# A change to a kernel

A Trainium2 kernel in raw Bass. Each change is traced through the code before it is run; then its result is given, and at the end why.

## The inputs

From the reference program:

~~~python
D_MODEL = 1024
BATCH = 1
SEQ = 256
DEPTH = 2
PLE_DIM = 256
N_EVEN = (DEPTH + 1) // 2
N_ODD = DEPTH // 2
DA_HEADS = 4
DA_HEAD_DIM = 64
DA_V_DIM = 2 * DA_HEAD_DIM
DA_QK_WIDTH = DA_HEADS * 2 * DA_HEAD_DIM
DA_WIDTH = DA_HEADS * DA_V_DIM
ROPE_THETA = 500000.0
ROT_DIM = DA_HEAD_DIM // 4
Q_BLOCK = 128
SC_WIDTH = 512
SC_WIDTH_CONV = 3
EVEN_IN_WIDTH = 3 * DA_QK_WIDTH // 2 * 2 // 2 * 0 + DA_QK_WIDTH * 2 + DA_WIDTH + 3 * SC_WIDTH
GM_WIDTH = D_MODEL
GM_GROUPS = 8
GM_GROUP_CH = GM_WIDTH // GM_GROUPS
GM_CHUNK = 128
D_FF = 2816
N_EXPERTS = 8
TOP_K = 2
MOE_BLOCK = 256
RMS_EPS = 1e-6
LN_EPS = 1e-5
HEAD_DIM = 64
D_MIX = D_MODEL
N_MIXERS = 4
N_GROUP_HEADS = D_MIX // (N_MIXERS * HEAD_DIM)
QB = 128
NEG = -1e30
TINY = 1e-30
BIG = 1e9
SWA_HEADS = N_GROUP_HEADS
SWA_KV_HEADS = 2
SWA_WINDOW = 128
MLA_HEADS = N_GROUP_HEADS
MLA_Q_RANK = 3 * D_MODEL // 16
MLA_KV_RANK = D_MODEL // 8
MLA_NOPE = 64
MLA_ROPE = 32
MLA_V = 64
ROPE_THETA_2 = 10000.0
NSA_CMP_LEN = 32
def setup_inputs(seed=0):
    out = dict(first_inputs(seed))
    for name, value in second_inputs(seed + 1).items():
        if name != "x":
            out[name + "_2"] = value
    return out
def setup_inputs(seed=0):
    import zlib
    import numpy as np
    out = dict(_drawn_inputs(seed))
    spreads = {}
    factors = {'ln_ple': 3.44,
     'c_ln_b': 4.944,
     'norm_mix_g_2': 8.0,
     'norm_mlp_g_2': 4.542,
     'b_ada_2': 2.674,
     'swa_sinks_2': 28.112,
     'mla_q_norm_g_2': 8.0,
     'mla_kv_norm_g_2': 8.0,
     'nsa_cmp_pos_k_2': 8.0,
     'nsa_cmp_pos_v_2': 31.15,
     'nsa_cmp_k_w1_2': 4.334,
     'nsa_cmp_k_w2_2': 4.198,
     'final_norm_g_2': 8.293}
    for name, (base, spread) in spreads.items():
        noise = np.random.default_rng([zlib.crc32(name.encode()), seed]).standard_normal(out[name].shape)
        drawn = base * np.exp(spread * noise) if base else spread * noise
        out[name] = jnp.asarray(drawn.astype(out[name].dtype))
    for name, factor in factors.items():
        out[name] = (out[name] * factor).astype(out[name].dtype)
    return out
~~~

## The kernel

This version passes the check below. Parts that the changes do not touch are left out, as marked.

~~~python
import math
from contextlib import ExitStack
import numpy as np
import concourse.bass as bass
from concourse import mybir
F32 = mybir.dt.float32
F32R = mybir.dt.float32r
I32 = mybir.dt.int32
U32 = mybir.dt.uint32
ALU = mybir.AluOpType
ACT = mybir.ActivationFunctionType
AX = mybir.AxisListType
P = 128
D = 1024
S = 256
KT = D // P
QB = S // P
BANK = 512
# ... lines 19 to 21 left out
PAIRS = 3
MOE_PAIRS = 4
F1 = 2816
NE = 8
J1 = F1 // 256
# ... lines 27 to 43 left out
W_FFN0 = W_OUT0 + 4
W_PLE0 = W_FFN0 + 3 * J1
W_CIN = W_PLE0 + 5
W_COUT = W_CIN + 8
W_MOE = W_COUT + 4
W_PLE1 = W_MOE + 3 * J1 * NE
W_BLK = W_PLE1 + 5
# ... lines 51 to 54 left out
def buffers_of_halves():
    moe = range(2 * W_MOE, 2 * W_PLE1)
    buffer = [(m - moe.start) % MOE_PAIRS if m in moe else m % PAIRS for m in range(2 * SLOTS)]
    held, before = {}, []
# ... lines 59 to 61 left out
    return buffer, before
BUFFER, BEFORE = buffers_of_halves()
def reach(done):
    m = done
    while m < 2 * SLOTS and BEFORE[m] < done:
# ... lines 67 to 72 stand in the diff
    return W_MOE + (3 * s + 4 if s < STEPS - 1 else 3 * s + 2)
def slots_by_expert():
    out = []
    for e in range(NE):
        for j in range(J1 + 1):
            s = e * J1 + j
            out += [up_slot(s), up_slot(s) + 1] if j < J1 else []
# ... lines 80 to 83 left out
for _n, _w in [("gain", 80), ("subln", 1), ("conv", 12), ("invf", 1), ("bs", 8), ("router", 64),
               ("iota", 8), ("c", 8), ("bada", 64), ("mlag", 6), ("pos", 64), ("nsac", 2 * NCMP), ("ident", P),
               ("cmpw2", 2 * 192), ("before", P), ("slot", 2 * P), ("rot0", P), ("rotm", P), ("cosm", S), ("sinm", S),
               ("alibi", 2 * S), ("causal", 2 * S), ("window", 2 * S), ("ple", 4 * S)]:
# ... lines 88 to 103 left out
def build(nc, a, out):
    stream, consts, pos, lam_in, ln_rows, w_s, sinks, bada_rows, fin_row, x_in = (
        a[n] for n in ("stream", "consts", "pos", "lam", "ln_rows", "w_s", "sinks", "bada_rows", "fin_row", "x"))
    with ExitStack() as ctx:
        def sb(name, shape, dt=F32):
            return ctx.enter_context(nc.sbuf_tensor(name, shape, dt))
        def sem(name):
            return ctx.enter_context(nc.semaphore(name))
        ps = ctx.enter_context(nc.psum_tensor("ps", [P, 8, BANK], F32))
# ... lines 113 to 117 left out
        h_hi = sb("h_hi", [P, 2, BANK], F32R)
        h_lo = sb("h_lo", [P, 2, BANK], F32R)
        resid = sb("resid", [P, QB, D])
        xT = sb("xT", [P, KT, S])
        rows = sb("rows", [P, QB, D])
        ff = sb("ff", [P, 3, BANK])
# ... lines 124 to 153 left out
        def col(name, a=0, n=None):
            lo, hi = COLS[name]
            return con[:, lo + a:(lo + a + n if n is not None else hi)]
        ident = col("ident")
# ... lines 158 to 177 left out
        blk_hi, blk_lo = (v[:, :, :].rearrange("p q n -> p (q n)")[:, 0:512]
                          .rearrange("p (v l n) -> p v l n", v=2, n=16) for v in (h_hi, h_lo))
# ... lines 180 to 196 left out
        def bank(b, n=1):
# ... lines 198 to 214 left out
        rowsT_ready = sem("rowsT_ready")
        gained = sem("gained")
# ... lines 217 to 234 left out
        mixed_ready = sem("mixed_ready")
        mixed_kept = sem("mixed_kept")
        heads_ready = sem("heads_ready")
        catT_ready = sem("catT_ready")
# ... lines 239 to 244 stand in the diff
        act_ready = sem("act_ready")
        hid_ready = sem("hid_ready")
        ple_gated = sem("ple_gated")
        gelu_done = sem("gelu_done")
# ... lines 249 to 257 left out
        class Pass:
            def __init__(self, name, chunk, landed, hi_ready, lo_ready, done, first_slot):
                self.chunk, self.landed, self.first = chunk, landed, first_slot
                self.hi_ready, self.lo_ready, self.done = hi_ready, lo_ready, done
# ... lines 262 to 301 left out
        EH = 2 * 3 * J1
# ... lines 303 to 313 left out
        def _(sp):
# ... lines 315 to 318 left out
            moe1 = (W_MOE + 3 * J1 * NE) // RING
# ... lines 320 to 339 left out
            sp.dma_start(out.rearrange("(b p) n -> p b n", p=P), rows[:, :, :]).then_inc(out_done, 16)
            sp.wait_ge(out_done, 16)
        @block.tensor
        def _(pe):
# ... lines 344 to 346 left out
            def product(out_, lhs, rhs, start, stop):
                pe.matmul(out_, lhs[0], rhs[0], start=start, stop=False)
                pe.matmul(out_, lhs[0], rhs[1], start=False, stop=False)
                return pe.matmul(out_, lhs[1], rhs[0], start=False, stop=stop)
            unsplit = [0]
            def rowsT(k):
                for n in range(4):
                    h, t = n // 2, n % 2
                    if n < 2:
                        pe.wait_ge(rows_scaled, QB * (k + (k >= 6)) + t + 1)
                    for i in range(4):
                        f = slice((4 * h + i) * P, (4 * h + i + 1) * P)
                        last = pe.transpose(ps[:, 4 + n, i * P:(i + 1) * P], rows[:, t, f], ident)
                    last.then_inc(rowsT_ready, 1)
                if k == 4:
                    return
                pe.wait_ge(normed, 4 * (k - (k > 4)) + 2)
                unsplit[0] = 4 * (k - (k > 4)) + 4
# ... lines 365 to 373 left out
                                   (x_hi[:, k, :], x_lo[:, k, :]), k == 0, k == KT - 1)
                last.then_inc(half_done, 1)
            def tiles(n0, count, job0, fresh, first=0):
                for s in range(first, count):
                    if s >= 4 or not fresh:
# ... lines 379 to 398 stand in the diff
                        w = half_slot(2 * n0 + k // 2, 2)
                    for t in range(QB):
                        last = product(ps[:, 4 + t, :], [v[:, k, t * P:(t + 1) * P] for v in (x_hi, x_lo)],
                                       [v[:, k % 2, :] for v in w], k == 0, k == KT - 1)
                    if k % 2:
                        last.then_inc(half_done, 1)
            def cat_transpose(tiles_):
                for t in range(QB):
                    for half in range(tiles_ // 4):
                        for i in range(4):
                            f = 4 * half + i
                            last = pe.transpose(ps[:, 4 + 2 * t + half, i * P:(i + 1) * P],
                                                rows[:, t, f * P:(f + 1) * P], ident)
                        last.then_inc(catT_ready, 1)
            def attention(layer):
                groups = attention_groups(layer)
                base = GROUP_BASE[0 if layer is None else layer + 1]
# ... lines 416 to 501 left out
            def down(n, j, ready, first, final):
                pe.wait_ge(hid_ready, ready(j))
                for kk in range(2):
                    row_tile(2 * n + kk, [v[:, j % 2, kk * S:(kk + 1) * S] for v in (h_hi, h_lo)], 4,
                             first and kk == 0, final and kk == 1, branch=True)
            def swiglu(n0):
# ... lines 508 to 510 left out
                for j in range(J1 + 1):
                    if j < J1:
                        up(n, [2 * (j % 2), 2 * (j % 2) + 1], j, ready)
                        n += 2
                    if j >= 1:
                        down(n, j - 1, ready, j == 1, j == J1)
# ... lines 517 to 519 left out
            rowsT(0)
# ... lines 521 to 525 left out
            for t in range(8):
                last = pe.matmul(ps[:, 4 + t // 2, (t % 2) * S:(t % 2 + 1) * S], col("rot0"), zqk[:, t, :],
# ... lines 528 to 535 left out
            pe.wait_ge(heads_ready, 1)
            cat_transpose(4)
            pe.wait_ge(catT_kept, 2)
            pe.wait_ge(conv_ready, 1)
            row_product(W_OUT0, 4, branch=True)
# ... lines 541 to 551 stand in the diff
            row_product(W_CIN + 4, 4)
            pe.wait_ge(ws_masked, 1)
            for t in range(QB):
                pe.wait_ge(vn_ready, t + 1)
                for half in range(2):
                    for i in range(4):
                        g = 4 * half + i
                        last = pe.matmul(ps[:, 2 * t + half, i * P:(i + 1) * P], ws[:, g, :],
# ... lines 560 to 564 left out
            row_product(W_COUT, 4, branch=True)
            rowsT(4)
            pe.wait_ge(gained, 20)
            for t in range(QB):
                for k in range(KT):
                    last = pe.matmul(ps[:, 0, t * 8:(t + 1) * 8], xT[:, k, t * P:(t + 1) * P],
                                     col("router", k * 8, 8), start=k == 0, stop=k == KT - 1)
            last.then_inc(logits_ready, 1)
            pe.wait_ge(member_ready, 1)
            pe.matmul(ps[:, 1, 0:8], col("before"), member[:, 0, :], start=True, stop=True)
            pe.matmul(ps[:, 1, 8:16], col("before"), member[:, 1, :], start=True, stop=False)
# ... lines 576 to 579 left out
            def gather(w, ready):
                pe.wait_ge(w.sel_ready, ready)
                for half_ in range(2):
                    for i in range(4):
                        f = 4 * half_ + i
                        for t in range(QB):
                            last = pe.matmul(ps[:, 6 + half_, i * P:(i + 1) * P], rows[:, t, f * P:(f + 1) * P],
# ... lines 587 to 601 left out
            def moe_down(s):
                e, j = s // J1, s % J1
# ... lines 604 to 606 left out
                for kk in range(2):
                    w = half_slot(2 * down_slot(s) + kk, 1)
                    for h in range(2):
                        last = product(ps[:, 4 + h, :], [v[:, s % 2, kk * P:(kk + 1) * P] for v in (h_hi, h_lo)],
                                       [v[:, 0, h * BANK:(h + 1) * BANK] for v in w],
                                       j == 0 and kk == 0, j == J1 - 1 and kk == 1)
                    last.then_inc(half_done, 1)
            def moe_scatter(e, t):
# ... lines 615 to 620 left out
                for h in range(2):
                    last = pe.matmul(ps[:, 6 + h, :], selT[:, t, :], y_rows[:, h * BANK:(h + 1) * BANK],
                                     start=True, stop=True)
                last.then_inc(moe.scattered, 1)
            def moe_step(s):
                e, j = s // J1, s % J1
# ... lines 627 to 653 left out
            def expert(w, turn_, x):
# ... lines 655 to 660 left out
                def up(i, b, k0):
                    for h in range(2):
# ... lines 663 to 667 left out
                        last.then_inc(w.done, 1)
                def turn(j):
                    pe.wait_ge(w.hid_ready, e(J1, j + 1))
# ... lines 671 to 674 left out
                def down(i, j):
                    pe.wait_ge(w.hidT_lo, e(J1, j + 1))
                    for kk in range(2):
                        m = weights(2 * i + kk, 1)
                        for h in range(2):
                            last = product(ps[:, 4 + h, :], [v[:, j % 2, kk * P:(kk + 1) * P] for v in (h_hi, h_lo)],
                                           [v[:, 0, h * BANK:(h + 1) * BANK] for v in m],
                                           j == 0 and kk == 0, j == J1 - 1 and kk == 1)
                        last.then_inc(w.done, 1)
                n = 0
                for j in range(J1 + 1):
                    if j < J1:
# ... lines 687 to 695 left out
                    if j < J1:
# ... lines 697 to 704 left out
                for t in range(QB):
                    for h in range(2):
                        last = pe.matmul(ps[:, (4, 2)[t] + h, :], selT[:, t, :], y_rows[:, h * BANK:(h + 1) * BANK],
# ... lines 708 to 711 left out
                moe_step(s)
            moe_turn(STEPS - 1)
            moe_down(STEPS - 1)
            pe.wait_ge(moe.y_kept, 2 * NE)
            for t in range(QB):
# ... lines 717 to 723 stand in the diff
                pe.wait_ge(c_split, l + 1)
                pe.wait_ge(resid_ready, 6 + 3 * l)
                for part in range(6):
                    if part == 2:
                        pe.wait_ge(resid_ready, 7 + 2 * l)
                    if part >= 4:
                        pe.wait_ge(ada_taken, 8 * l + 2 * (part - 3))
                    for k in range(KT):
                        row_tile(2 * (n0 + B_ADA) + KT * part + k, (c_hi[:, k, :], c_lo[:, k, :]),
                                 2 * (part % 4), k == 0, k == KT - 1, blocks=1)
                rowsT(6 + 2 * l)
# ... lines 735 to 769 left out
                for which in range(2):
                    if which == 1:
                        pe.wait_ge(mlaheads_kept, l + 1)
                        for h in range(4):
                            pe.matmul(ps[:, 2 + h // 2, (h % 2) * S:(h % 2 + 1) * S], col("rotm"), qm[:, h, :],
                                      start=True, stop=True)
                        last = pe.matmul(ps[:, 1, 0:S], col("rotm"), zT[:, T_KPE, :], start=True, stop=True)
# ... lines 777 to 785 left out
                pe.matmul(ps[:, 7, 32:32 + NCMP], col("cmpw2", 192 * l, P), hidc[:, 0, 0:NCMP], start=True, stop=True)
                pe.matmul(ps[0:NCMP, 7, 64:128], hidc[:, 1, 0:NCMP], col("cmpw2", 192 * l + P, 64), start=True, stop=True)\
# ... lines 788 to 794 left out
                row_product(n0 + B_OUT, 4, branch=True)
                rowsT(7 + 2 * l)
                step0 = J1 + l * J2
# ... lines 798 to 808 left out
        def _(dve):
            steps = [0]
            def link(ins):
                steps[0] += 1
                ins.then_inc(dve_step, 1)
                dve.wait_ge(dve_step, steps[0])
            split_at, split_end = [0], [2 * W_PLE1]
            def split_to(m_end):
                for m in range(split_at[0], min(m_end, split_end[0])):
                    dve.wait_ge(hi_ready, m + 1)
                    a = m % 2 * HALF
                    hi, lo = half_buffer(m)
                    dve.tensor_tensor(lo, ring[:, m // 2 % RING, a:a + HALF], hi.bitcast(F32), ALU.subtract)\
                        .then_inc(lo_ready, 1)
                    split_at[0] = m + 1
            def slots_done(n):
                split_to(reach(2 * n))
                dve.wait_ge(half_done, 2 * n)
            def split(hi, lo, src):
                link(dve.tensor_copy(hi, src))
                return dve.tensor_tensor(lo, src, hi.bitcast(F32), ALU.subtract)
            roots = [0]
            def root(src, n, scale, eps):
                dve.tensor_scalar(stat[:, 0:n], src, scale, eps, ALU.mult, ALU.add).then_inc(root_asked, 1)
# ... lines 833 to 845 left out
            ahead = [0]
            def norm(k, gain, shift=None, splits=True):
                norm_rows()
                split_to(ahead[0])
                def lo(b):
# ... lines 851 to 853 left out
                    dve.tensor_tensor(x_lo[at], xT[at], x_hi[at].bitcast(F32), ALU.subtract).then_inc(normed, 1)
                for b in range(4):
                    h, t = b // 2, b % 2
                    dve.wait_ge(rowsT_ready, 4 * k + b + 1)
                    src = ps[:, 4 + b, :].rearrange("p (f s) -> p f s", f=4)
# ... lines 859 to 863 left out
                    ins.then_inc(gained, 1)
# ... lines 865 to 871 left out
            def add_branch(end, gate=None):
# ... lines 873 to 875 left out
                for t in range(QB):
# ... lines 877 to 880 left out
                    src = bank(4 + 2 * t, 2)
                    if gate is not None:
                        link(dve.tensor_tensor(rows[:, t, :], src, gate, ALU.mult))
                        src = rows[:, t, :]
                    ins = dve.tensor_tensor(resid[:, t, :], resid[:, t, :], src, ALU.add)
                ins.then_inc(resid_ready, 1)
            def attention(layer, meanwhile=None):
                groups = attention_groups(layer)
                base = GROUP_BASE[0 if layer is None else layer + 1]
                def soften(i):
# ... lines 891 to 893 left out
                    src = bank(2 * (g % 2), 2).rearrange("p (u k) -> p u k", u=4)[:, :, 0:kw]
# ... lines 895 to 919 left out
                def finish(i):
# ... lines 921 to 927 left out
                    src = ps[:, 6 + g % 2, 0:4 * w].rearrange("p (u n) -> p u n", u=4)
# ... lines 929 to 937 left out
                    if kind.startswith("nsa"):
                        b = "csw".index(kind[3])
                        if (kind, qb) == ("nsac", 0):
                            dve.wait_ge(gates_ready, layer + 1)
# ... lines 942 to 966 left out
            def hidden(j, ready, done, paired):
# ... lines 968 to 977 left out
                split(h_hi[:, p, :], h_lo[:, p, :], ff[:, 2, :]).then_inc(hid_ready, 1)
                hids[0] += 1
            def keep_cat(count, before, gain=None):
                for n in range(count):
# ... lines 982 to 984 left out
                    src = ps[:, 4 + 2 * t + h, :].rearrange("p (f s) -> p f s", f=4)
# ... lines 986 to 992 left out
            def split_c():
                link(dve.tensor_copy(c_hi[:, :, :], bc(csilu[:, :], P)))
                dve.tensor_tensor(c_lo[:, :, :], bc(csilu[:, :], P), c_hi[:, :, :].bitcast(F32), ALU.subtract)\
# ... lines 996 to 998 left out
            split_to(PAIRS)
            dve.wait_ge(resid_in, 16)
            norm(0, gain(0))
            split_to(PAIRS + 1)
            dve.wait_ge(params_in, 16 * 4)
            link(dve.tensor_copy(ang, posi[:, :]))
            link(dve.tensor_scalar(ang, ang, col("invf"), None, ALU.mult))
# ... lines 1006 to 1008 left out
            split_to(PAIRS + 2)
# ... lines 1010 to 1019 left out
            split_to(PAIRS + 4)
            for i in range(2):
                link(dve.tensor_tensor_reduce(out=rows[:, 0, 0:64], in0=lamv[:, 128 * i:128 * i + 64],
# ... lines 1023 to 1025 left out
            split_to(2 * W_BCH + PAIRS)
            dve.wait_ge(lam_exp, 1)
            link(dve.tensor_tensor(lam[:, 0:1], lam[:, 3:4], lam[:, 2:3], ALU.subtract))
# ... lines 1029 to 1031 left out
            link(dve.tensor_scalar(sub8[:, :], col("subln"), 1.0 - LAMBDA_INIT, None, ALU.mult))
            split_to(2 * (W_BCH + 1) + PAIRS)
# ... lines 1034 to 1037 left out
            rtmp = rows[:, :, :].rearrange("p b (t s) -> p (b t) s", s=S)
            link(dve.tensor_tensor(rtmp, rot, rep(sin0, 8), ALU.mult))
            split_to(2 * (W_BCH + 1) + PAIRS + 1)
            link(dve.tensor_tensor(zqk, zqk, rep(cos0, 8), ALU.mult))
            split_to(2 * (W_BCH + 1) + PAIRS + 2)
            dve.tensor_tensor(zqk, zqk, rtmp, ALU.add).then_inc(roped, 1)
            split_to(2 * W_V + PAIRS)
# ... lines 1045 to 1047 left out
            for i in range(4):
                ins = dve.tensor_scalar(zh[:, i, :], zc[:, i, :], col("conv", 3 * i + 2, 1), None, ALU.mult)
            link(ins)
            for tap in (1, 0):
                lag = 2 - tap
                for i in range(4):
                    ins = dve.scalar_tensor_tensor(out=zh[:, i, lag:S], in0=zc[:, i, 0:S - lag],
                                                   scalar=col("conv", 3 * i + tap, 1), in1=zh[:, i, lag:S],
# ... lines 1056 to 1058 left out
            slots_done(W_OUT0)
            def keep_conv():
                split(x_hi[:, 4:8, :], x_lo[:, 4:8, :], zh).then_inc(conv_ready, 1)
            attention(None, keep_conv)
            heads = rows[:, :, 0:512].rearrange("p b (h n) -> p b h n", h=4)
# ... lines 1064 to 1073 left out
            keep_cat(2, 0, sub8[:, 0:1])
            dve.wait_ge(csilu_ready, 1)
            split_c()
            add_branch(W_OUT0 + 4)
            dve.wait_ge(resid_ready, 1)
# ... lines 1079 to 1101 stand in the diff
            norm(3, gain(3))
            slots_done(W_COUT)
            for t in range(QB):
                dve.wait_ge(gelu_done, 4 + 2 * t + 2)
                for half in range(2):
                    ins = dve.bn_stats(bn[:, t, half, :], v_rows[:, t, half * BANK:(half + 1) * BANK])
# ... lines 1108 to 1112 left out
            for t in range(QB):
                link(dve.tensor_scalar(v_rows[:, t, :], v_rows[:, t, :], mv[:, t, 0:1], stat[:, t:t + 1],
                                       ALU.subtract, ALU.mult))
                link(dve.tensor_tensor(v_rows[:, t, :], v_rows[:, t, :], ln_g, ALU.mult))
                dve.tensor_tensor(v_rows[:, t, :], v_rows[:, t, :], ln_b, ALU.add).then_inc(vn_ready, 1)
            for t in range(QB):
                for half in range(2):
                    dve.wait_ge(spatial_ready, 2 * t + half + 1)
                    for i in range(4):
                        g = 4 * half + i
                        ins = dve.scalar_tensor_tensor(out=rows[:, t, g * P:(g + 1) * P],
                                                       in0=ps[:, 2 * t + half, i * P:(i + 1) * P],
                                                       scalar=col("bs", g, 1), in1=u_rows[:, t, g * P:(g + 1) * P],
# ... lines 1126 to 1133 left out
            for t in range(QB):
# ... lines 1135 to 1137 left out
                ins = dve.tensor_tensor(route[:, t, 1, 0:1], top[:, t, 1:2], top[:, t, 0:1], ALU.subtract)
# ... lines 1139 to 1146 left out
            for t in range(QB):
                for n in range(2):
                    ins = dve.tensor_scalar(route[:, t, 2 + n, :], col("iota"), route[:, t, 0, n:n + 1],
# ... lines 1150 to 1169 left out
            def select(w, n):
                rank = col("slot", w.chunk * P, P)
# ... lines 1172 to 1177 left out
            def take(w, counts, c0=0):
# ... lines 1179 to 1183 left out
                for h in range(2):
                    dve.wait_ge(w.gathered_hi, counts[h])
                    f = slice(4 * h, 4 * h + 4)
                    dve.tensor_tensor(x_lo[:, f, c0:c0 + P], xT[:, f, 0:P], x_hi[:, f, c0:c0 + P].bitcast(F32),
                                      ALU.subtract).then_inc(w.gathered_lo, 1)
            def moe_lo(s):
                dve.wait_ge(moe.hidT_hi, s + 1)
                c = 256 * (s % 2)
                dve.tensor_tensor(h_lo[:, s % 2, 0:256], ps[:, 2, c:c + 256], h_hi[:, s % 2, 0:256].bitcast(F32),
                                  ALU.subtract).then_inc(moe.hidT_lo, 1)
# ... lines 1194 to 1196 left out
            def moe_step(s):
                e, j = s // J1, s % J1
                n = up_slot(s)
                if s >= 1:
                    split_to(reach(2 * (n + 1)))
                    moe_lo(s - 1)
                split_to(reach(2 * (n + 2)))
# ... lines 1204 to 1220 left out
            def expert(w, turn, x, at):
                def e(per, plus):
                    return turn * (2 * per) + (x * per + plus)
                def ahead(halves):
                    for m in range(at[0], min(x * EH + halves + PAIRS, BODY)):
                        dve.wait_ge(w.hi_ready, turn * BODY + (2 * w.first + m + 1))
                        a = m % 2 * HALF
                        dve.tensor_tensor(w_lo[:, m % PAIRS, :], ring[:, m // 2 % RING, a:a + HALF],
                                          w_hi[:, m % PAIRS, :].bitcast(F32), ALU.subtract).then_inc(w.lo_ready, 1)
                        at[0] = m + 1
                def lo(j):
                    dve.wait_ge(w.hidT_hi, e(J1, j + 1))
                    c = 256 * (j % 2)
                    dve.tensor_tensor(h_lo[:, j % 2, 0:256], ps[:, 2, c:c + 256], h_hi[:, j % 2, 0:256].bitcast(F32),
                                      ALU.subtract).then_inc(w.hidT_lo, 1)
                for j in range(J1):
                    if j >= 1:
                        ahead(2 * swiglu_up(j))
                        lo(j - 1)
                    ahead(2 * (swiglu_up(j) + 1))
                    dve.wait_ge(w.act_ready, e(J1, j + 1))
# ... lines 1242 to 1246 left out
                ahead(EH - 2)
                lo(J1 - 1)
                ahead(EH)
# ... lines 1250 to 1253 left out
                ins.then_inc(w.merged, 1)
                dve.wait_ge(w.merged, e(1, 2))
            select(moe, 0)
            take(moe, [1, 2])
            for s in range(STEPS):
# ... lines 1259 to 1275 stand in the diff
            norm_rows()
            dve.wait_ge(rows_scaled, 14)
            dve.wait_ge(fin_in, 16)
            for t in range(QB):
                ins = dve.tensor_tensor(resid[:, t, :], rows[:, t, :], ln_g, ALU.mult)
# ... lines 1281 to 1284 left out
            for l in range(2):
                n0 = W_BLK + l * B_ALL
                for part in range(4):
                    slots_done(n0 + B_ADA + 4 * (part + 1))
# ... lines 1289 to 1298 left out
                link(dve.tensor_tensor(ada[:, :], ada[:, :], col("bada", 32 * l, 32), ALU.add))
# ... lines 1300 to 1303 left out
                slots_done(n0 + B_IN)
# ... lines 1305 to 1310 left out
                split_to(2 * (n0 + B_IN + 3) + PAIRS)
# ... lines 1312 to 1314 left out
                split_to(2 * (n0 + B_IN + LATENT_SLOTS) + PAIRS)
# ... lines 1316 to 1320 left out
                split_to(2 * (n0 + B_IN + LATENT_SLOTS) + PAIRS + 1)
                dve.wait_ge(latroot_ready, l + 1)
                link(dve.reciprocal(flat0[:, 2 * S:4 * S], lat))
                for t, r, g in ((T_CKV, 2, 0), (T_CQ, 3, 1), (T_CQ + 1, 3, 2)):
                    ins = dve.scalar_tensor_tensor(out=zT[:, t, :], in0=zT[:, t, :], scalar=col("mlag", 3 * l + g, 1),
                                                   in1=flat0[:, r * S:(r + 1) * S], op0=ALU.mult, op1=ALU.mult)
                link(ins)
                split_to(2 * (n0 + B_IN + LATENT_SLOTS) + PAIRS + 3)
                split(lat_hi, lat_lo, zT[:, T_CKV:T_CKV + 3, :]).then_inc(latent_ready, 1)
                split_to(2 * (n0 + B_IN + LATENT_SLOTS) + PAIRS + 5)
                dve.memset(blk[:, :, :, NCMP:16], 0.0)
                for which in range(2):
                    for par in range(2):
                        z = zT[64 * par:64 * par + 64, T_KC + which, :].rearrange("p (n l) -> p l n", l=16)
                        for hi in range(2):
                            ins = dve.tensor_tensor(
                                blk[64 * par:64 * par + 64, which, 8 * hi:8 * hi + 8, 0:NCMP],
                                z[:, par:16:2, hi:hi + NCMP],
                                bc(col("pos", 32 * l + 16 * which + 8 * hi, 8)[64 * par:64 * par + 64], NCMP), ALU.add)
                link(ins)
                split(blk_hi, blk_lo, blk).then_inc(cmpblk_ready, 1)
                split_to(2 * (n0 + B_CMP + 1) + PAIRS)
                dve.wait_ge(mlarot_ready, l + 1)
                cm, sm = col("cosm"), col("sinm")
# ... lines 1345 to 1353 left out
                split_to(2 * (n0 + B_OUT) + PAIRS)
# ... lines 1355 to 1376 left out
        def _(act):
            steps = [0]
            def link(ins):
                steps[0] += 1
                ins.then_inc(act_step, 1)
                act.wait_ge(act_step, steps[0])
            split_at, split_end = [0], [2 * W_PLE1]
            def split_to(m_end):
                for m in range(split_at[0], min(m_end, split_end[0])):
                    n, a = m // 2, m % 2 * HALF
                    act.wait_ge(landed[n % RING], 16 * (n // RING + 1))
                    if BEFORE[m] >= 0:
                        act.wait_ge(half_done, BEFORE[m] + 1)
                    act.activation(half_buffer(m)[0], ring[:, n % RING, a:a + HALF], ACT.Copy).then_inc(hi_ready, 1)
                    split_at[0] = m + 1
            def slots_done(n):
                split_to(reach(2 * n))
                act.wait_ge(half_done, 2 * n)
            norms = [0]
            def square_rows():
                if norms[0]:
                    act.wait_ge(resid_ready, norms[0])
                act.activation(rows[:, 1, :], resid[:, 1, :], ACT.Square, accum_out=stat[:, 9:10]).then_inc(squared, 1)
                norms[0] += 1
            def norm_hi(k):
                square_rows()
                for b in range(4):
                    h, t = b // 2, b % 2
                    act.wait_ge(gained, 4 * k + b + 1)
# ... lines 1406 to 1416 left out
            act.activation(csilu[:, :], col("c"), ACT.Silu).then_inc(csilu_ready, 1)
            def keep_tiles(dst, count, n0, first=0):
                for s in range(first, count):
                    slots_done(n0 + s + 1)
                    act.activation(dst[:, 2 * s:2 * s + 2, :].rearrange("p a s -> p (a s)"),
                                   ps[:, s % 4, :], ACT.Copy).then_inc(projT_kept, 1)
            def attention(layer):
                groups = attention_groups(layer)
                base = GROUP_BASE[0 if layer is None else layer + 1]
# ... lines 1426 to 1453 left out
            def keep_cat(count, before, gain=None):
                for n in range(count):
                    act.wait_ge(catT_ready, before + n + 1)
                    t, half = (n, 0) if count == 2 else (n // 2, n % 2)
                    act.activation(x_hi[:, 4 * half:4 * half + 4, t * P:(t + 1) * P],
                                   ps[:, 4 + 2 * t + half, :].rearrange("p (f s) -> p f s", f=4),
                                   ACT.Copy, scale=1.0 if gain is None else gain).then_inc(catT_hi, 1)
            def activations(j, done, func, paired):
                slots_done(done)
                act.activation(acth[:, j % 2, :], ps[:, (2 if paired else 1) * (j % 2), :], func)\
                    .then_inc(act_ready, 1)
            split_to(PAIRS)
# ... lines 1466 to 1474 left out
            slots_done(W_V + 2)
# ... lines 1476 to 1478 left out
            split_to(2 * (W_OUT0 + 4) + PAIRS)
            norm_hi(1)
            for j in range(J1):
                activations(j, W_FFN0 + swiglu_up(j) + 1, ACT.Silu, True)
            slots_done(W_PLE0)
            act.dma_start(ln_g, ln_rows[0].partition_broadcast(P)).then_inc(ln_in, 16)
            act.dma_start(ln_b, ln_rows[1].partition_broadcast(P)).then_inc(ln_in, 16)
            act.dma_start(ws, w_s).then_inc(ln_in, 16)
# ... lines 1487 to 1494 stand in the diff
            for part, dst in enumerate((u_rows, v_rows)):
                slots_done(W_CIN + 4 * part + 4)
                for b in range(4):
                    act.activation(dst[:, b // 2, (b % 2) * BANK:(b % 2 + 1) * BANK], ps[:, 4 * part + b, :], ACT.Gelu)\
                        .then_inc(gelu_done, 1)
            keep_cat(4, 2)
            split_to(2 * (W_COUT + 4) + PAIRS)
# ... lines 1502 to 1510 left out
            def moe_hi(s):
                act.wait_ge(moe.hidT_ready, s + 1)
                c = 256 * (s % 2)
                act.activation(h_hi[:, s % 2, 0:256], ps[:, 2, c:c + 256], ACT.Copy).then_inc(moe.hidT_hi, 1)
            def keep_y(e):
                slots_done(down_slot(e * J1 + J1 - 1) + 1)
                for h in range(2):
                    act.activation(y_rows[:, h * BANK:(h + 1) * BANK], ps[:, 4 + h, :], ACT.Copy)                        .then_inc(moe.y_kept, 1)
            def moe_step(s):
                e, j = s // J1, s % J1
# ... lines 1521 to 1523 left out
                if s >= 1:
                    split_to(reach(2 * (n + 1)))
                    moe_hi(s - 1)
                slots_done(n + 2)
# ... lines 1528 to 1539 left out
            def expert(w, turn, x, at):
                def e(per, plus):
                    return turn * (2 * per) + (x * per + plus)
                def ahead(halves):
                    for m in range(at[0], min(x * EH + halves + PAIRS, BODY)):
# ... lines 1545 to 1547 left out
                        if m >= PAIRS:
                            act.wait_ge(w.done, turn * BODY + (2 * w.first + m + 1 - PAIRS))
# ... lines 1550 to 1552 left out
                def done(halves):
                    ahead(halves)
                    act.wait_ge(w.done, turn * BODY + (2 * w.first + x * EH + halves))
                ahead(0)
                def hi(j):
                    act.wait_ge(w.hidT_ready, e(J1, j + 1))
                    c = 256 * (j % 2)
                    act.activation(h_hi[:, j % 2, 0:256], ps[:, 2, c:c + 256], ACT.Copy).then_inc(w.hidT_hi, 1)
                for j in range(J1):
                    if j >= 1:
                        ahead(2 * swiglu_up(j))
                        hi(j - 1)
                    done(2 * (swiglu_up(j) + 1))
# ... lines 1566 to 1570 left out
                ahead(EH - 2)
                hi(J1 - 1)
                done(EH)
                for h in range(2):
                    act.activation(y_rows[:, h * BANK:(h + 1) * BANK], ps[:, 4 + h, :], ACT.Copy)\
# ... lines 1576 to 1579 left out
                moe_step(s)
            split_to(reach(2 * down_slot(STEPS - 1)))
            moe_hi(STEPS - 1)
            keep_y(NE - 1)
            with act.If(overflowing(act)):
# ... lines 1585 to 1591 stand in the diff
            for l in range(2):
                n0 = W_BLK + l * B_ALL
                if l == 1:
                    split_to(2 * n0 + PAIRS)
                    act.wait_ge(resid_ready, 9)
                    act.dma_start(grow[:, :, :].rearrange("p a n -> p (a n)"), bada_rows[1].partition_broadcast(P))\
                        .then_inc(bada_in, 16)
                split_to(2 * (n0 + B_IN) + PAIRS)
                norm_hi(6 + 2 * l)
                keep_tiles(zT, LATENT_SLOTS, n0 + B_IN)
                split_to(2 * (n0 + B_IN + LATENT_SLOTS) + PAIRS + 1)
# ... lines 1603 to 1605 left out
                act.activation(gates[:, :, 0:12], ps[:, 7, 0:2 * P].rearrange("p (b n) -> p b n", b=2)[:, :, 0:12],
                               ACT.Sigmoid).then_inc(gates_ready, 1)
                keep_tiles(zT, 9, n0 + B_IN, LATENT_SLOTS)
                slots_done(n0 + B_SMALL)
                act.activation(v2.rearrange("p b n -> p (b n)"), bank(4, 2), ACT.Copy).then_inc(vrows_kept, 1)
                slots_done(n0 + B_CMP)
# ... lines 1612 to 1614 left out
                slots_done(n0 + B_OUT)
# ... lines 1616 to 1622 left out
                split_to(2 * (n0 + B_MLP) + PAIRS)
# ... lines 1624 to 1626 left out
            slots_done(SLOTS)
# ... lines 1628 to 1648 left out
def row_slots(w):
    return [row_tiles(w[j:j + 256], 2) for j in range(0, w.shape[0], 256)]
def swiglu_slots(w1, w3, w2, up_slots):
    a, b, c = up_slots(w1), up_slots(w3), row_slots(w2)
    out = []
    for j in range(J1 + 1):
        if j < J1:
# ... lines 1656 to 1659 left out
def expert_ups(w1, w3):
    out = []
    for j in range(J1):
        both = np.concatenate([w[:, 256 * j:256 * (j + 1)] for w in (w1, w3)], 1)
        out.append([row_tiles(both[0:512], 4), row_tiles(both[512:1024], 4)])
    return out
def lay_out(i):
    f = np.float32
    slots = []
    w = np.asarray(i["a_w_in"])[0]
    slots += tile_slots(w[:, 0:1024]) + tile_slots(w[:, 1536:3072])
    wv = w[:, 1024:1536]
    slots += [row_tiles(wv[0:512], 4), row_tiles(wv[512:1024], 4)]
# ... lines 1673 to 1679 stand in the diff
    m1, m3, m2 = (np.asarray(i[n])[0] for n in ("moe_w1", "moe_w3", "moe_w2"))
    ups, downs = [], []
    for e in range(NE):
        ups += expert_ups(m1[e], m3[e])
        downs += row_slots(m2[e])
# ... lines 1685 to 1691 stand in the diff
        for part in (sh1, sc1, sh2, sc2, g1, g2):
            slots += row_slots(part)
        w = np.asarray(i["w_in_2"])[l]
        z = {}
        at = 0
# ... lines 1697 to 1709 left out
        slots += tile_slots(np.concatenate(cols, 1))
        wv = np.concatenate([z["swav"], z["vs"], z["vw"], z["mobv"]], 1)
        slots += [row_tiles(wv[0:512], 4), row_tiles(wv[512:1024], 4)]
# ... lines 1713 to 1721 left out
        slots.append(small)
        for n in ("nsa_cmp_k_w1_2", "nsa_cmp_v_w1_2"):
            slots.append(row_tiles(np.asarray(i[n])[l], 16))
        slots += row_slots(np.asarray(i["w_out_2"])[l])
        a, b = tile_slots(np.asarray(i["w_up_2"])[l]), row_slots(np.asarray(i["w_down_2"])[l])
        for j in range(J2 + 1):
            if j < J2:
                slots.append(a[j])
            if j >= 1:
                slots.append(b[j - 1])
    assert len(slots) == SLOTS, (len(slots), SLOTS)
    stream = np.stack(slots)
    del slots
# ... lines 1735 to 1743 left out
    half = 8
    inv = np.float32(500000.0) ** (-np.arange(0, 16, 2, dtype=f) / np.float32(16))
    invf = np.zeros((2, 64), f)
    invf[:, 0:half] = inv
    invf[:, half:2 * half] = inv
# ... lines 1749 to 1796 left out
    con["ple"] = np.concatenate([row_tiles(np.ascontiguousarray(p[l, 0].T), 2) for l in range(2)], 1)
# ... lines 1798 to 1822 left out
~~~

## The check

Each version is built for the chip and then run in the instruction-level simulator with its race detector on. The run must end, and the outputs must be finite and agree with the reference within bounds. A version can fail by a data race, a semaphore race, a deadlock, NaN or inf, wrong values, a read of memory that it has not written, or a refusal by the build. The simulator fills memory that was never written with NaN and refuses most reads of bytes that still belong to an earlier tile.

## Change 1, to the kernel above

~~~diff
--- before.py
+++ after.py
@@ -67,6 +67,7 @@
         m += 1
     return m
 STEPS = NE * J1
+PLE_H = (1, 0)
 def up_slot(s):
     return W_MOE + (3 * s - 1 if s else 0)
 def down_slot(s):
@@ -239,6 +240,7 @@
         catT_hi = sem("catT_hi")
         catT_kept = sem("catT_kept")
         ple_split = sem("ple_split")
+        more_ple_split = sem("more_ple_split")
         c_split = sem("c_split")
         ada_taken = sem("ada_taken")
         resid_ready = sem("resid_ready")
@@ -379,20 +381,22 @@
                         pe.wait_ge(projT_kept, job0 + s - 3)
                     for i in range(2):
                         feature_tile(2 * (n0 + s) + i, s % 4, i)
-            def row_tile(m, lhs, b0, start, stop, blocks=QB, branch=False):
+            def row_tile(m, lhs, b0, start, stop, blocks=QB, branch=False, over=0):
                 w = half_slot(m, 1)
                 for t in range(blocks):
                     for h in range(2):
+                        if over and (t, h) == (1, 1):
+                            pe.wait_ge(gained, over)
                         last = product(ps[:, b0 + 2 * t + h, :], [v[:, t * P:(t + 1) * P] for v in lhs],
                                        [v[:, 0, h * BANK:(h + 1) * BANK] for v in w], start, stop)
                     if branch and stop and t == 0:
                         last.then_inc(first_rows, 1)
                 last.then_inc(half_done, 1)
-            def row_product(n0, b0, branch=False):
+            def row_product(n0, b0, branch=False, over=0):
                 for k in range(KT):
                     x_tile(k)
                     row_tile(2 * n0 + k, (x_hi[:, k, :], x_lo[:, k, :]), b0, k == 0, k == KT - 1,
-                             branch=branch)
+                             branch=branch, over=over if k == 0 else 0)
             def value_rows(n0):
                 for k in range(KT):
                     if k % 2 == 0:
@@ -541,11 +545,12 @@
             rowsT(1)
             swiglu(W_FFN0)
             def ple(layer, n0):
-                row_product(n0, 0)
                 pe.wait_ge(ple_split, layer + 1)
                 for k in range(2):
-                    row_tile(2 * (n0 + 4) + k, [v[:, 0, k * S:(k + 1) * S] for v in (h_hi, h_lo)], 4, k == 0, k == 1)
-            rowsT(2)
+                    row_tile(2 * n0 + k, [v[:, PLE_H[layer], k * S:(k + 1) * S] for v in (h_hi, h_lo)], 0,
+                             k == 0, k == 1)
+                rowsT((2, 5)[layer])
+                row_product(n0 + 1, 4, over=4 * (2, 5)[layer] + 4)
             ple(0, W_PLE0)
             rowsT(3)
             row_product(W_CIN, 0)
@@ -717,7 +722,7 @@
                 moe_scatter(NE - 1, t)
             with pe.If(overflowing(pe)):
                 more_experts(second_pass)
-            rowsT(5)
+                pe.wait_ge(more_ple_split, 2)
             ple(1, W_PLE1)
             for l in range(2):
                 n0 = W_BLK + l * B_ALL
@@ -1079,23 +1084,26 @@
             norm(1, gain(1))
             for j in range(J1):
                 hidden(j, lambda j: j + 1, W_FFN0 + swiglu_up(j) + 1, True)
+            def split_ple(layer, done):
+                split(h_hi[:, PLE_H[layer], :], h_lo[:, PLE_H[layer], :],
+                      col("ple", 2 * S * layer, 2 * S)).then_inc(done, 1)
+            slots_done(W_FFN0 + 3 * J1 - 1)
+            split_ple(0, ple_split)
             add_branch(W_FFN0 + 3 * J1)
+            ahead[0] += 2
             dve.wait_ge(resid_ready, 2)
             def ple(layer, n):
                 for t in range(QB):
                     for half in range(2):
                         c = slice(half * BANK, (half + 1) * BANK)
                         dve.wait_ge(ple_gated, 4 * layer + 2 * t + half + 1)
-                        link(dve.tensor_tensor(rows[:, t, c], rows[:, t, c], ps[:, 4 + 2 * t + half, :], ALU.mult))
+                        link(dve.tensor_tensor(rows[:, t, c], rows[:, t, c], ps[:, 2 * t + half, :], ALU.mult))
                         ins = dve.tensor_tensor(resid[:, t, c], resid[:, t, c], rows[:, t, c], ALU.add)
                         if (t, half) == (1, 1):
                             ins.then_inc(resid_ready, 1)
                             dve.wait_ge(resid_ready, n)
                         else:
                             link(ins)
-            def split_ple(layer):
-                split(h_hi[:, 0, :], h_lo[:, 0, :], col("ple", 2 * S * layer, 2 * S)).then_inc(ple_split, 1)
-            split_ple(0)
             norm(2, gain(2))
             slots_done(W_PLE0 + 5)
             ple(0, 3)
@@ -1259,17 +1267,24 @@
                 moe_step(s)
             split_to(reach(2 * down_slot(STEPS - 1)))
             moe_lo(STEPS - 1)
+            slots_done(W_PLE1 - 1)
+            split_ple(1, ple_split)
             split_to(2 * W_PLE1)
             for t in range(QB):
                 moe_merge(NE - 1, t)
             dve.wait_ge(moe.merged, 2 * NE)
             with dve.If(overflowing(dve)):
                 more_experts(second_pass)
+                src = col("ple", 2 * S, 2 * S)
+                dve.tensor_copy(h_hi[:, PLE_H[1], :], src).then_inc(more_ple_split, 1)
+                dve.wait_ge(more_ple_split, 1)
+                dve.tensor_tensor(h_lo[:, PLE_H[1], :], src, h_hi[:, PLE_H[1], :].bitcast(F32), ALU.subtract)\
+                    .then_inc(more_ple_split, 1)
             split_end[0] = 2 * SLOTS
             split_to(2 * W_PLE1 + PAIRS)
             dve.memset(most[:, 1:2], 0.0).then_inc(resid_ready, 1)
             dve.wait_ge(resid_ready, 5)
-            split_ple(1)
+            ahead[0] = 2 * W_PLE1 + 2 + PAIRS
             norm(5, gain(5))
             slots_done(W_PLE1 + 5)
             ple(1, 6)
@@ -1487,8 +1502,9 @@
             def ple(layer):
                 slots_done((W_PLE0, W_PLE1)[layer] + 5)
                 for b in range(4):
-                    act.activation(rows[:, b // 2, (b % 2) * BANK:(b % 2 + 1) * BANK], ps[:, b, :], ACT.Sigmoid)\
+                    act.activation(rows[:, b // 2, (b % 2) * BANK:(b % 2 + 1) * BANK], ps[:, 4 + b, :], ACT.Sigmoid)\
                         .then_inc(ple_gated, 1)
+            split_to(2 * (W_PLE0 + 1) + PAIRS)
             norm_hi(2)
             ple(0)
             norm_hi(3)
@@ -1585,7 +1601,7 @@
                 more_experts(second_pass)
             act.dma_start(ln_g, fin_row[0].partition_broadcast(P)).then_inc(fin_in, 16)
             split_end[0] = 2 * SLOTS
-            split_to(2 * W_PLE1 + PAIRS)
+            split_to(2 * (W_PLE1 + 1) + PAIRS)
             norm_hi(5)
             ple(1)
             square_rows()
@@ -1673,7 +1689,7 @@
     slots += row_slots(np.asarray(i["a_w_out"])[0])
     slots += swiglu_slots(*(np.asarray(i[n])[0] for n in ("ffn_w1", "ffn_w3", "ffn_w2")), tile_slots)
     pg, pp = np.asarray(i["ple_gate"]), np.asarray(i["ple_proj"])
-    slots += row_slots(pg[0]) + row_slots(pp[0])
+    slots += row_slots(pp[0]) + row_slots(pg[0])
     w = np.asarray(i["c_w_in"])[0]
     slots += row_slots(w[:, 0:1024]) + row_slots(w[:, 1024:2048])
     slots += row_slots(np.asarray(i["c_w_out"])[0])
@@ -1685,7 +1701,7 @@
     for s in range(STEPS + 1):
         slots += ups[s] if s < STEPS else []
         slots += [downs[s - 1]] if s >= 1 else []
-    slots += row_slots(pg[1]) + row_slots(pp[1])
+    slots += row_slots(pp[1]) + row_slots(pg[1])
     for l in range(2):
         w = np.asarray(i["w_ada_2"])[l]
         sh1, sc1, g1, sh2, sc2, g2 = (w[:, n * D:(n + 1) * D] for n in range(6))
~~~

### Trace

1. The hunks, in order.
- `PLE_H = (1, 0)` chooses the `h_hi`/`h_lo` row per layer.
- New semaphore `more_ple_split`.
- `row_tile`/`row_product` gain `over`, a wait on `gained` before the (1,1) bank, at k = 0 only.
- PE `ple`: projection first into banks 0..3 from slot n0, then `rowsT`, then the gate product into banks 4..7 from n0+1.
- PE overflow branch: wait on `more_ple_split` at 2; `rowsT(5)` moves into `ple`.
- DVE: `split_ple` moves earlier, `ahead[0] += 2`, and `ple` reads banks 0..3.
- DVE after the MoE: an early split, a re-split in the overflow branch, and `ahead[0]` set outright.
- ACT: sigmoid from banks 4..7, and `split_to` runs two halves further, twice.
- Host: `pp` before `pg`, twice.

2. Does the slot layout match? `row_slots` cuts 256 rows per slot. PLE_DIM 256 gives one slot and 1024 rows give four. Projection halves are 2*n0+0,1; gate halves are 2*(n0+1)+0..7, ending at 2*n0+9. `slots_done(W_PLE0 + 5)` covers all ten, and PE consumes them in stream order. Both layers agree.

3. Is `h_hi[:, 1]` free for layer 0? J1 = 11; the last hidden block j = 10 uses row 0, and j = 9 uses row 1. The swiglu has 33 slots, with down(9) at offset 31 and down(10) at 32. `slots_done(W_FFN0 + 3 * J1 - 1)` waits for 32 slots, so down(9) has finished reading row 1. Row 0 is untouched.

4. Can that wait block PE? Before waiting, DVE runs `split_to(reach(2 * n))`. It covers the halves whose predecessor is done, with three buffers up to about 2*W_PLE0+0. ACT supplies them through its last `activations` and `slots_done(W_PLE0)`. Down(10) needs only hid_ready, already posted by `hidden(10)`, and its weight halves. No cycle.

5. Banks 0..3 at the layer 0 projection: they were the swiglu up banks, read by ACT (`acth`) and by DVE in `hidden`. PE waits for `ple_split` 1, posted after `hidden(10)`; DVE had waited for ACT's value there. This orders both readers.

6. Deadlock around norm 2? ACT runs `split_to(2 * (W_PLE0 + 1) + PAIRS)` before `norm_hi(2)`. Its last half is 2*W_PLE0+4, whose buffer predecessor is 2*W_PLE0+1, the second projection half. PE computes that before `rowsT(2)` and needs no norm. It needs lo halves 2*W_PLE0 and +1 from DVE. `add_branch` takes the end slot and its middle is left out; the norm's `split_to(ahead[0])` comes after `norm_rows()`. A branch ending at slot 2*W_PLE0/2 has to release the ring to reach(2*W_PLE0), which is +3 halves, and the change's `+= 2` fits that start. Then ACT proceeds, squares, and DVE continues to +5. The printed lines show no cycle.

7. `rowsT(2)` writes banks 4..7, which `add_branch` reads. It waits for `rows_scaled` 5 and 6 (k = 2), produced after the resid sum. Ordered.

8. The riskiest access: the gate product overwrites banks 4..7 just after `rowsT`, while DVE takes them. PE waits for `normed` 4k+2. That means lo(0) and lo(1) are done, so banks 4 and 5 have been read. Bank 7 (t=1, h=1) waits for `gained` 4k+4: 12 for k = 2, 24 for k = 5, which agrees with the existing wait of 20 for k = 4. What of bank 6, read at b = 2? `normed` 4k+2 covers it if lo(1) is issued after gain(2), on a VectorE queue that the Trainium skill's PSUM page calls strict FIFO. Whether the loop trails by one is in the omitted lines 865 to 871. The lo of b needs ACT's hi of b, which waits for `gained`, so a trailing lo is the natural shape, and no printed line contradicts it. This stays the least certain point.

9. Does `over` deadlock? DVE's gains need only `rowsT_ready`, already posted, and ACT's hi. ACT and DVE have split weights to +5 beforehand, so no.

10. After layer 0: ACT reads 4..7 after `slots_done`, and DVE reads 0..3 after `ple_gated` and its own `slots_done`. `rowsT(3)` waits for rows scaled after the resid update, so both reads are behind it; `row_product(W_CIN, 0)` follows norm 3.

11. Layer 1, row 0: STEPS = 88, so s = 87 uses row 1 and s = 86 row 0. down_slot(86) = W_MOE+262, down_slot(87) = W_MOE+263 = W_PLE1-1. `slots_done(W_PLE1 - 1)` covers down(86). The split reads constants and writes 512 columns. Any alias of columns 256..511 would be in left-out lines; none is visible.

12. Banks 0 to 2 for layer 1: activations use banks 0 and 1, and the transposed hidden uses bank 2. `moe_lo(STEPS - 1)` reads bank 2 after ACT's `hidT_hi`, and `ple_split` 2 follows it. The scatter banks 6, 7 and y banks 4, 5 are untouched until `rowsT(5)`, which waits for scaling after the merges.

13. Overflow branch: experts overwrite row 0, and the scatter uses banks 4, 5, 2, 3. DVE re-splits after `w.merged`, with its own wait at 1 between copy and subtract, then posts 2. PE waits for 2 in its branch, so banks 2, 3 and row 0 are both ordered. The wait and increments sit under the same condition; `link` is not used inside it.

14. Halves at W_PLE1: the split is capped at `2 * W_PLE1` until `split_end` is raised. DVE then splits +3, enough for the projection; ACT goes to +5 once the projection is done; DVE's `ahead[0]` = 2*W_PLE1+5 matches. No cycle.

15. After `ple(1)`: ADA tiles write bank 0 onward behind `resid_ready` 6, posted at DVE's last addition, after its read of bank 3. Closed.

16. Operand rules: DVE's multiply takes one PSUM input, ACT reads PSUM fp32, and the copies write F32R in SBUF as before. Legal.

17. Weighing: most counts, buffer rows and banks examined close on printed lines; bank 6 in step 8 rests on the trailing lo, and step 6 on the `add_branch` body. The riskiest new access is the gate product over banks 6 and 7, held by `normed` 4k+2 and `pe.wait_ge(gained, over)`. The change is expected to pass, with a race on bank 6 as the main alternative.

Verdict before the run: it passes the check (chance of passing: 80 in 100).

### Result

The version passed the check. It also gave the right result on a Trainium2 chip.

## Why change 1 passed

A near version failed with a data race:

~~~text
PsumBankConflict: PSUM bank conflict (core 0): PE WRITE(ps) and the earlier DVE READ(ps) both use PSUM bank 7, partitions 0-31, and nothing orders them: the earlier instruction is DVE instruction #262 and engine PE is only synchronized with DVE instructions through #261.
Prior Instruction I-15332 : DVE TensorTensor wait:S[rowsT_ready]>=12 out=[dt.float32@xT_set+1152:[[2048, 128], [256, 4], [1, 128]]] in=[dt.float32@ps_set+3584:[[4096, 128], [1, 512]], dt.float32@con_set+20:[[4570, 128], [1, 4], [0, 128]]] op=AluOpType.mult  update:S[gained]++1
[cut]
~~~

From that version to this one (the hunks that bear on the fault; 2 others are left out):

~~~diff
--- before.py
+++ after.py
@@ -382,8 +382,10 @@
                     for i in range(2):
                         feature_tile(2 * (n0 + s) + i, s % 4, i)
-            def row_tile(m, lhs, b0, start, stop, blocks=QB, branch=False):
+            def row_tile(m, lhs, b0, start, stop, blocks=QB, branch=False, over=0):
                 w = half_slot(m, 1)
                 for t in range(blocks):
                     for h in range(2):
+                        if over and (t, h) == (1, 1):
+                            pe.wait_ge(gained, over)
                         last = product(ps[:, b0 + 2 * t + h, :], [v[:, t * P:(t + 1) * P] for v in lhs],
                                        [v[:, 0, h * BANK:(h + 1) * BANK] for v in w], start, stop)
@@ -391,9 +393,9 @@
                         last.then_inc(first_rows, 1)
                 last.then_inc(half_done, 1)
-            def row_product(n0, b0, branch=False):
+            def row_product(n0, b0, branch=False, over=0):
                 for k in range(KT):
                     x_tile(k)
                     row_tile(2 * n0 + k, (x_hi[:, k, :], x_lo[:, k, :]), b0, k == 0, k == KT - 1,
-                             branch=branch)
+                             branch=branch, over=over if k == 0 else 0)
             def value_rows(n0):
                 for k in range(KT):
@@ -549,5 +551,5 @@
                              k == 0, k == 1)
                 rowsT((2, 5)[layer])
-                row_product(n0 + 1, 4)
+                row_product(n0 + 1, 4, over=4 * (2, 5)[layer] + 4)
             ple(0, W_PLE0)
             rowsT(3)
~~~

The tightest place is the first gate product after `rowsT(2)`. The transposes fill banks 4 to 7, DVE reads them one by one into `xT`, and PE then overwrites the same banks in the order 4, 5, 6, 7. PE's older wait is `pe.wait_ge(normed, 4 * (k - (k > 4)) + 2)`, which is 10 for k = 2.

The near version had only that wait. Its message names PE's write against DVE #262, which waits for `rowsT_ready` 12, reads `ps_set+3584` (7 x 512, bank 7) and increments `gained`; PE was ordered only through #261. In this version `over=4 * (2, 5)[layer] + 4` gives 12 and 24, and `if over and (t, h) == (1, 1): pe.wait_ge(gained, over)` stands before bank 4 + 2 + 1 = 7. The twelfth `gained` increment belongs to that read (4k + b + 1 with k = 2, b = 3). The wait is needed only at k = 0, since later tiles follow on PE's queue.

The deciding rule comes from the message and the PSUM page: an engine's write must be ordered behind another engine's access to the same bank and quadrant. The page says the chip does not arbitrate and raises `PSUM_COLLISION`. The near version's behaviour on a chip is not run.

The trace in hindsight. Two statements in it are false, though neither changes the verdict. Step 11 says that no alias of `h_hi` columns 256..511 is visible, but the printed `blk_hi, blk_lo` views cover columns 0..511 of row 0; the printed code writes them only in the later block layers, after layer 1's `ple`. Step 8 gives the older wait as `normed` 4k+2, which holds for k = 2, but the printed expression gives 18 for k = 5, because norm 4 posts no `normed` increments. Step 8 decided it: it set the new PE writes against DVE's reads and found `gained` 12 and 24 guarding bank 7. Its open doubt, bank 6, rested on left-out loop lines and a guess that `lo` trails by one block. The near run supports the guess: PE was ordered through #261, and the unordered #262 was the bank 7 read, with no report for bank 6. Step 6 also leaned on the unseen `add_branch` body; the pass shows no hang there. Step 5's `hidden` ordering stood partly on left-out lines too.

To carry over. When a product is moved onto PSUM banks that another engine is still draining, match each bank's first overwrite, in write order, to the semaphore count of that bank's last read. A wait for the product's operands may cover only some of the banks.
